# Rebalanced decode score units, earlier sample-row loads, and second-block routing spread through the first value phase

A Trainium2 kernel in raw Bass, reviewed for correctness before it was run.

## The reference

~~~python
import math
import jax, jax.numpy as jnp
from jax import lax
import numpy as np
D_MODEL = 1024
BATCH = 1
SEQ = 512
DEPTH = 1
DEC_BATCH = 8
DEC_SEQ = 1
PAST_LEN = 4096
PAGE_SIZE = 128
MLA_HEADS = 8
MLA_NOPE = 64
MLA_ROPE = 32
MLA_V = 64
KV_RANK = 128
ROPE_THETA = 10000.0
FOX_HEADS = 8
FOX_DIM = 64
D_MIX = MLA_HEADS * MLA_V + FOX_HEADS * FOX_DIM
Q_BLOCK = 128
SPLITS = (MLA_HEADS * MLA_NOPE, MLA_HEADS * MLA_ROPE, KV_RANK, MLA_ROPE,
          FOX_HEADS * FOX_DIM, FOX_HEADS * FOX_DIM, FOX_HEADS * FOX_DIM, FOX_HEADS)
D_IN_PROJ = MLA_HEADS * (MLA_NOPE + MLA_ROPE) + KV_RANK + MLA_ROPE + 3 * FOX_HEADS * FOX_DIM + FOX_HEADS
PEER_HEADS = 8
PEER_KEYS = 128
PEER_EXPERTS = PEER_KEYS * PEER_KEYS
PEER_DKEY = 256
PEER_TOPK = 16
PEER_BLOCK = 128
NORM_EPS = 1e-6
NEG_INF = -1e30
kernel_name = 'hybrid_mla_fox_peer_step'
def rmsnorm(x, g):
    x32 = x.astype(jnp.float32)
    y = x32 * lax.rsqrt(jnp.mean(x32 * x32, axis=-1, keepdims=True) + NORM_EPS)
    return (y * g.astype(jnp.float32)).astype(x.dtype)
def rope(x, pos):
    half = MLA_ROPE // 2
    inv = jnp.power(ROPE_THETA, -jnp.arange(half, dtype=jnp.float32) / half)
    ang = pos.astype(jnp.float32)[:, None] * inv
    if x.ndim == 4:
        ang = ang[:, None, :]
    cos, sin = jnp.cos(ang), jnp.sin(ang)
    x32 = x.astype(jnp.float32)
    x1, x2 = x32[..., :half], x32[..., half:]
    return jnp.concatenate([x1 * cos - x2 * sin, x1 * sin + x2 * cos], axis=-1).astype(x.dtype)
def causal_block_attention(q_parts, k_parts, v, q_pos, k_pos, scale, c_q=None, c_k=None):
    B, T, H, _ = q_parts[0].shape
    qb = min(Q_BLOCK, T)
    nb = T // qb
    def blocks(a):
        return jnp.swapaxes(a.reshape((B, nb, qb) + a.shape[2:]), 0, 1)
    xs = (tuple(blocks(q) for q in q_parts), q_pos.reshape(nb, qb))
    if c_q is not None:
        xs = xs + (blocks(c_q),)
        ck = jnp.transpose(c_k, (0, 2, 1))[:, :, None, :]
    def one_block(args):
        qs, pos = args[0], args[1]
        s = None
        for qi, ki in zip(qs, k_parts):
            spec = 'bqhd,bsd->bhqs' if ki.ndim == 3 else 'bqhd,bshd->bhqs'
            term = jnp.einsum(spec, qi, ki, preferred_element_type=jnp.float32)
            s = term if s is None else s + term
        s = s * scale
        if c_q is not None:
            s = s + jnp.transpose(args[2].astype(jnp.float32), (0, 2, 1))[..., None] - ck
        mask = k_pos[None, :] <= pos[:, None]
        s = jnp.where(mask[None, None], s, NEG_INF)
        p = jax.nn.softmax(s, axis=-1)
        return jnp.einsum('bhqs,bshd->bqhd', p.astype(v.dtype), v)
    out = lax.map(one_block, xs)
    return jnp.swapaxes(out, 0, 1).reshape(B, T, H, v.shape[-1])
def token_mixers(xn, past, w_in, b_forget, g_q_nope, g_q_pe, g_ckv, g_k_pe, w_ukv, g_k_nope,
                 g_fox_q, g_fox_k, g_out_mla, g_out_fox, w_o):
    B, T, _ = xn.shape
    n_past = 0 if past is None else past[0].shape[1]
    pos = n_past + jnp.arange(T, dtype=jnp.int32)
    proj = jnp.einsum('btd,de->bte', xn, w_in)
    split_points = np.cumsum(SPLITS)[:-1].tolist()
    q_nope, q_pe, ckv, kpe, fq, fk, fv, f_logit = jnp.split(proj, split_points, axis=-1)
    q_nope = rmsnorm(q_nope.reshape(B, T, MLA_HEADS, MLA_NOPE), g_q_nope)
    q_pe = rope(rmsnorm(q_pe.reshape(B, T, MLA_HEADS, MLA_ROPE), g_q_pe), pos)
    ckv = rmsnorm(ckv, g_ckv)
    kpe = rope(rmsnorm(kpe, g_k_pe), pos)
    fq = rmsnorm(fq.reshape(B, T, FOX_HEADS, FOX_DIM), g_fox_q)
    fk = rmsnorm(fk.reshape(B, T, FOX_HEADS, FOX_DIM), g_fox_k)
    fv = fv.reshape(B, T, FOX_HEADS, FOX_DIM)
    logf = jax.nn.log_sigmoid((f_logit + b_forget).astype(jnp.float32))
    if past is None:
        ckv_all, kpe_all, fk_all, fv_all, logf_all = ckv, kpe, fk, fv, logf
    else:
        p_ckv, p_kpe, p_fk, p_fv, p_logf = past
        ckv_all = jnp.concatenate([p_ckv, ckv], axis=1)
        kpe_all = jnp.concatenate([p_kpe, kpe], axis=1)
        fk_all = jnp.concatenate([p_fk, fk], axis=1)
        fv_all = jnp.concatenate([p_fv, fv], axis=1)
        logf_all = jnp.concatenate([p_logf.astype(jnp.float32), logf], axis=1)
    S = n_past + T
    k_pos = jnp.arange(S, dtype=jnp.int32)
    kv = jnp.einsum('bsr,re->bse', ckv_all, w_ukv).reshape(B, S, MLA_HEADS, MLA_NOPE + MLA_V)
    k_nope = rmsnorm(kv[..., :MLA_NOPE], g_k_nope)
    v_mla = kv[..., MLA_NOPE:]
    o_mla = causal_block_attention((q_nope, q_pe), (k_nope, kpe_all), v_mla, pos, k_pos,
                                   (MLA_NOPE + MLA_ROPE) ** -0.5)
    c = jnp.cumsum(logf_all.astype(jnp.float32), axis=1)
    o_fox = causal_block_attention((fq,), (fk_all,), fv_all, pos, k_pos, FOX_DIM ** -0.5,
                                   c_q=c[:, n_past:], c_k=c)
    mixed = jnp.concatenate([rmsnorm(o_mla.reshape(B, T, MLA_HEADS * MLA_V), g_out_mla),
                             rmsnorm(o_fox.reshape(B, T, FOX_HEADS * FOX_DIM), g_out_fox)], axis=-1)
    out = jnp.einsum('bte,ed->btd', mixed, w_o)
    return out, (ckv, kpe, fk, fv, logf)
def peer_ffn(xn, w_peer_q, peer_sub_keys, peer_u, peer_v):
    B, T, D = xn.shape
    N = B * T
    n_blocks = -(-N // PEER_BLOCK)
    pad = n_blocks * PEER_BLOCK - N
    xf = jnp.pad(xn.reshape(N, D), ((0, pad), (0, 0))).reshape(n_blocks, PEER_BLOCK, D)
    def one_block(xb):
        q = jnp.einsum('td,de->te', xb, w_peer_q).reshape(PEER_BLOCK, PEER_HEADS, 2, PEER_DKEY // 2)
        s = jnp.einsum('thpc,hpkc->thpk', q, peer_sub_keys, preferred_element_type=jnp.float32)
        top_s, top_i = lax.top_k(s, PEER_TOPK)
        cand_s = (top_s[:, :, 0, :, None] + top_s[:, :, 1, None, :]).reshape(PEER_BLOCK, PEER_HEADS, PEER_TOPK * PEER_TOPK)
        cand_i = (top_i[:, :, 0, :, None] * PEER_KEYS + top_i[:, :, 1, None, :]).reshape(PEER_BLOCK, PEER_HEADS, PEER_TOPK * PEER_TOPK)
        best_s, best_pos = lax.top_k(cand_s, PEER_TOPK)
        expert = jnp.take_along_axis(cand_i, best_pos, axis=-1)
        gate = jax.nn.softmax(best_s, axis=-1)
        u = peer_u[expert]
        act = jax.nn.gelu(jnp.einsum('thkd,td->thk', u, xb, preferred_element_type=jnp.float32), approximate=False)
        return jnp.einsum('thk,thkd->td', (gate * act).astype(peer_v.dtype), peer_v[expert])
    y = lax.map(one_block, xf).reshape(n_blocks * PEER_BLOCK, D)[:N]
    return y.reshape(B, T, D).astype(xn.dtype)
def decoder_layer(x, past, g_attn, w_in, b_forget, g_q_nope, g_q_pe, g_ckv, g_k_pe, w_ukv, g_k_nope,
                  g_fox_q, g_fox_k, g_out_mla, g_out_fox, w_o, g_ffn, w_peer_q, peer_sub_keys, peer_u, peer_v):
    mix, rows = token_mixers(rmsnorm(x, g_attn), past, w_in, b_forget, g_q_nope, g_q_pe, g_ckv, g_k_pe,
                             w_ukv, g_k_nope, g_fox_q, g_fox_k, g_out_mla, g_out_fox, w_o)
    h = x + mix
    y = h + peer_ffn(rmsnorm(h, g_ffn), w_peer_q, peer_sub_keys, peer_u, peer_v)
    return y, rows
def setup_inputs(seed: int = 0) -> dict:
    key = jax.random.key(seed)
    k = jax.random.split(key, 32)
    f32 = jnp.float32
    def nrm(i, shape, scale):
        return scale * jax.random.normal(k[i], shape, f32)
    def gain(i, shape):
        return 1.0 + 0.1 * jax.random.normal(k[i], shape, f32)
    n_pages = PAST_LEN // PAGE_SIZE
    n_used = DEC_BATCH * n_pages
    n_pool = n_used + n_used // 4
    page_table = jax.random.permutation(k[7], n_pool)[:n_used].reshape(DEC_BATCH, n_pages).astype(jnp.int32)
    pool = (DEPTH, n_pool, PAGE_SIZE)
    return {
        'x_prompt': nrm(0, (BATCH, SEQ, D_MODEL), 1.0),
        'x_sample': nrm(1, (DEC_BATCH, DEC_SEQ, D_MODEL), 1.0),
        'cache_mla_latent': nrm(2, pool + (KV_RANK,), 1.0),
        'cache_mla_kpe': nrm(3, pool + (MLA_ROPE,), 1.0),
        'cache_fox_k': nrm(4, pool + (FOX_HEADS, FOX_DIM), 1.0),
        'cache_fox_v': nrm(5, pool + (FOX_HEADS, FOX_DIM), 1.0),
        'cache_fox_logf': jax.nn.log_sigmoid(3.0 + jax.random.normal(k[6], pool + (FOX_HEADS,), f32)),
        'page_table': page_table,
        'g_attn': gain(8, (DEPTH, D_MODEL)),
        'w_in': nrm(9, (DEPTH, D_MODEL, D_IN_PROJ), D_MODEL ** -0.5),
        'b_forget': jnp.linspace(1.0, 6.0, FOX_HEADS, dtype=f32)[None, :] + nrm(10, (DEPTH, FOX_HEADS), 0.1),
        'g_q_nope': gain(11, (DEPTH, MLA_NOPE)),
        'g_q_pe': gain(12, (DEPTH, MLA_ROPE)),
        'g_ckv': gain(13, (DEPTH, KV_RANK)),
        'g_k_pe': gain(14, (DEPTH, MLA_ROPE)),
        'w_ukv': nrm(15, (DEPTH, KV_RANK, MLA_HEADS * (MLA_NOPE + MLA_V)), KV_RANK ** -0.5),
        'g_k_nope': gain(16, (DEPTH, MLA_NOPE)),
        'g_fox_q': gain(17, (DEPTH, FOX_DIM)),
        'g_fox_k': gain(18, (DEPTH, FOX_DIM)),
        'g_out_mla': gain(19, (DEPTH, MLA_HEADS * MLA_V)),
        'g_out_fox': gain(20, (DEPTH, FOX_HEADS * FOX_DIM)),
        'w_o': nrm(21, (DEPTH, D_MIX, D_MODEL), D_MIX ** -0.5),
        'g_ffn': gain(22, (DEPTH, D_MODEL)),
        'w_peer_q': nrm(23, (DEPTH, D_MODEL, PEER_HEADS * PEER_DKEY), D_MODEL ** -0.5),
        'peer_sub_keys': nrm(24, (DEPTH, PEER_HEADS, 2, PEER_KEYS, PEER_DKEY // 2), (PEER_DKEY // 2) ** -0.5),
        'peer_u': nrm(25, (DEPTH, PEER_EXPERTS, D_MODEL), D_MODEL ** -0.5),
        'peer_v': nrm(26, (DEPTH, PEER_EXPERTS, D_MODEL), PEER_HEADS ** -0.5),
    }
def reference(x_prompt, x_sample, cache_mla_latent, cache_mla_kpe, cache_fox_k, cache_fox_v, cache_fox_logf,
              page_table, g_attn, w_in, b_forget, g_q_nope, g_q_pe, g_ckv, g_k_pe, w_ukv, g_k_nope,
              g_fox_q, g_fox_k, g_out_mla, g_out_fox, w_o, g_ffn, w_peer_q, peer_sub_keys, peer_u, peer_v):
    def gather(cache):
        g = cache[page_table]
        return g.reshape((g.shape[0], g.shape[1] * g.shape[2]) + g.shape[3:])
    y_prompt, y_sample = x_prompt, x_sample
    prompt_rows, sample_rows = [], []
    for l in range(DEPTH):
        lw = (g_attn[l], w_in[l], b_forget[l], g_q_nope[l], g_q_pe[l], g_ckv[l], g_k_pe[l], w_ukv[l],
              g_k_nope[l], g_fox_q[l], g_fox_k[l], g_out_mla[l], g_out_fox[l], w_o[l], g_ffn[l],
              w_peer_q[l], peer_sub_keys[l], peer_u[l], peer_v[l])
        y_prompt, rows_p = decoder_layer(y_prompt, None, *lw)
        past = (gather(cache_mla_latent[l]), gather(cache_mla_kpe[l]), gather(cache_fox_k[l]),
                gather(cache_fox_v[l]), gather(cache_fox_logf[l]))
        y_sample, rows_s = decoder_layer(y_sample, past, *lw)
        prompt_rows.append(rows_p)
        sample_rows.append(rows_s)
    lat_p, kpe_p, fk_p, fv_p, lf_p = [jnp.stack([r[i] for r in prompt_rows]) for i in range(5)]
    lat_s, kpe_s, fk_s, fv_s, lf_s = [jnp.stack([r[i] for r in sample_rows]) for i in range(5)]
    return (y_prompt, y_sample, lat_p, kpe_p, fk_p, fv_p, lf_p, lat_s, kpe_s, fk_s, fv_s, lf_s)
_drawn_inputs = setup_inputs
def setup_inputs(seed=0):
    import zlib
    import numpy as np
    out = dict(_drawn_inputs(seed))
    spreads = {}
    factors = {}
    for name, (base, spread) in spreads.items():
        noise = np.random.default_rng([zlib.crc32(name.encode()), seed]).standard_normal(out[name].shape)
        drawn = base * np.exp(spread * noise) if base else spread * noise
        out[name] = __import__('jax').numpy.asarray(drawn.astype(out[name].dtype))
    for name, factor in factors.items():
        out[name] = (out[name] * factor).astype(out[name].dtype)
    return out
~~~

## The kernel before

This version passed the check below.

Parts that the change does not touch are left out, as marked.

~~~python
from contextlib import ExitStack
import numpy as np
import concourse.bass as bass
from concourse import mybir
ALU = mybir.AluOpType
ACT = mybir.ActivationFunctionType
AX = mybir.AxisListType
F32 = mybir.dt.float32
U32 = mybir.dt.uint32
I32 = mybir.dt.int32
P = 128
D = 1024
DC = D // P
T = 512
NB = T // P
BD = 8
PAST = 4096
PAGE = 128
NPG = PAST // PAGE
H = 8
NOPE = 64
RP = 32
VD = 64
R = 128
FD = 64
KM = NOPE + RP
KF = FD + 2
QW = H * (KM + KF)
WIN = 2472
PHEADS = 8
NHP = 2 * PHEADS
TOPK = 16
SLOTS = PHEADS * TOPK
EPS = 1e-6
S_MLA = float(KM) ** -0.5
S_FOX = float(FD) ** -0.5
NEG = -1e30
RING = 8
KU = 4
NU = 2 * NPG
NCH = 8
CW = PAST // NCH
K_U1, K_V1, K_U2, K_V2 = range(0, 17), range(17, 32), range(32, 60), range(60, 64)
S_U, S_V = 106, 119
V_V2, V_U3 = range(0, 17), range(17, NPG)
HPG = [4, 2, 1, 1]
NG = [16 // m for m in HPG]
GB = [sum(NG[:b]) for b in range(NB)]
NGROUPS = sum(NG)
TAIL_QPE, TAIL_CKV, TAIL_KPE, TAIL_F = 0, 256, 384, 416
TAIL = 424
G_QN, G_QPE, G_CKV, G_KPE, G_KN, G_FQ, G_FK, G_BF = 0, 64, 96, 224, 256, 320, 384, 448
GS = 456
C_ID, C_MASK, C_TRI, C_ONES, C_COS, C_SIN, C_DIM, C_IOTA, C_END = 0, 128, 256, 384, 512, 592, 672, 706, 722
E_HM, E_BT, E_B, E_VE, E_PAR, E_MOD, E_END = 0, 256, 384, 392, 1416, 1418, 1420
def build(nc, x_prompt, x_sample, w_in, w_k, w_v, w_kT, w_o, w_q, sub_keys, gains, g_cols, g_ffn, consts, dec_consts,
          pages, page_rows, kt_pool, kpe_pool, vn_pool, logf_pool, peer_u, peer_v,
          y_prompt, y_sample, lat_p, kpe_p, fk_p, fv_p, lf_p, lat_s, kpe_s, fk_s, fv_s, lf_s):
    ctx = ExitStack()
    with ctx:
        def sb(name, shape, dt=F32):
            return ctx.enter_context(nc.sbuf_tensor(name, shape, dt))
        def sem(name):
            return ctx.enter_context(nc.semaphore(name))
        h_dram = nc.dram_tensor("h_scratch", (NB * P + BD, D), F32, kind="Internal").ap()
        qs_dram = nc.dram_tensor("q_scratch", (BD, QW), F32, kind="Internal").ap()
        ks_dram = nc.dram_tensor("k_scratch", (BD, QW), F32, kind="Internal").ap()
        vs_dram = nc.dram_tensor("v_scratch", (BD, H * FD), F32, kind="Internal").ap()
        cs_dram = nc.dram_tensor("c_scratch", (BD, R), F32, kind="Internal").ap()
        KB = 256
        arena = sb("arena", [P, 184 * KB])
        def part(kib, n):
            a = int(kib * KB)
            return arena[:, a:a + n]
        KT = part(0, 16 * T).rearrange("p (h t) -> p h t", h=16)
        V = part(32, NB * D).rearrange("p (b n) -> p b n", b=NB)
        QT = [part(48 + 8 * b, 16 * P).rearrange("p (h t) -> p h t", h=16) for b in range(NB)]
# ... lines 78 to 104 left out
        SA = part(0, PAST)
        CB = part(16, 2 * 3 * CW).rearrange("p (i k n) -> p i k n", i=2, k=3)
# ... lines 107 to 118 left out
        KS = part(0, QW)[0:BD, :]
        QK = part(5.25, 16 * KM)[0:BD, :]
        QN = part(11.5, 1024)[0:BD, :]
        QS = part(16, QW)[0:BD, :]
# ... lines 123 to 125 left out
        WO_S = [16, 20, 24, 32, 36, 40, 44, 48]
        wo_s = [part(k, D) for k in WO_S]
        WQ_S = [160, 168, 176, 0, 8, 52, 60, 144]
# ... lines 129 to 143 left out
        LG = part(168, PAST)
# ... lines 145 to 148 left out
        QKB = [7, 5, 6, 7, 5, 6, 7, 5]
        KVB = [5, 5, 5, 5, 2]
        OPB = [5, 6, 6, 6]
        XB = [5, 2, 2, 2]
        RB = [[4, 5, 6, 4], [4, 5, 2, 3], [4, 5, 2, 3], [4, 5, 2, 3]]
# ... lines 154 to 187 left out
        ps = ctx.enter_context(nc.psum_tensor("ps", [P, 8, 512], F32))
# ... lines 189 to 193 left out
        PT = [x.rearrange("p (i n) -> p i n", i=2) for x in [hb[:, :]] + [part(172, 1024)] * 3]
# ... lines 195 to 256 left out
        xn2_done = sem("xn2_done")
        q_ps = sem("q_ps")
        q_done = sem("q_done")
        qr_done = sem("qr_done")
# ... lines 261 to 273 left out
        w_done = sem("w_done")
        w_ps = sem("w_ps")
        W_done = sem("W_done")
        y_done = sem("y_done")
        dm_done = sem("dm_done")
        s_mT = sem("s_mT")
        s_h = sem("s_h")
        s_gT = sem("s_gT")
        ssk_in = sem("ssk_in")
        gates_done = sem("gates_done")
        oL_done = sem("oL_done")
        oLT_ps = sem("oLT_ps")
        v_step = sem("v_step")
        a_step = sem("a_step")
        dec_in = sem("dec_in")
        k_in = [sem(f"k_in{i}") for i in range(KU)]
        k_used = sem("k_used")
        n_ps = sem("n_ps")
        sqd_done = sem("sqd_done")
        sqd_used = sem("sqd_used")
        abr_done = sem("abr_done")
        dq_done = sem("dq_done")
        d_ps = sem("d_ps")
        chunk_r0 = sem("chunk_r0")
        chunk_done = sem("chunk_done")
        lg_gathered = sem("lg_gathered")
        dq_in = sem("dq_in")
        s_sum = sem("s_sum")
        s_op = sem("s_op")
        s_xn = sem("s_xn")
        s_tr = sem("s_tr")
# ... lines 305 to 329 left out
        ROWS = [P] * NB + [BD]
        SBLK = NB
        PROJ_ORDER = [3, 2, 4, 0, 1]
        ORDER = [SBLK] + list(range(NB))
        def k_landed(n):
            r = n // KU + 1
            return 128 * r if n < NU else 128 * (NU // KU) + 64 * (r - NU // KU)
        def gcol(i):
            return 32 * (i % 4) + i // 4
        LAST_ROWS = []
        for k in range(P):
# ... lines 341 to 345 left out
        def row_of(kind, k):
            return 2 * P * (NB - 1) + P + LAST_ROWS.index((kind, k))
        def v_row(b, k):
            return 2 * P * b + P + k if b < NB - 1 else row_of("token", k)
        @block.sync
        def _(sp):
# ... lines 352 to 365 left out
            def store_rows(t):
# ... lines 367 to 375 left out
                sp.dma_start(outs[1], rp9[0:n, 8, :]).then_inc(rows_out, 16)
                kf = Kk[0:n, H * KM:].rearrange("p (h d) -> p h d", h=H)
                sp.dma_start(outs[2].rearrange("t (h d) -> t h d", h=H), kf[:, :, 0:FD]).then_inc(rows_out, 16)
                sp.dma_start(outs[3], fv).then_inc(rows_out, 16)
                sp.dma_start(outs[4], lf[0:n, b, :]).then_inc(rows_out, 16)
                if b == SBLK:
                    sp.dma_start(qs_dram, Qk[0:n, :]).then_inc(s_rows, 16)
                    sp.dma_start(ks_dram, Kk[0:n, :]).then_inc(s_rows, 16)
                    sp.dma_start(vs_dram, Vs[0:n, :]).then_inc(s_rows, 16)
                    sp.dma_start(cs_dram, ckvn[0:n, :]).then_inc(s_rows, 16)
# ... lines 386 to 407 left out
            sp.dma_start(h_dram[0:P, :], h_of[0]).then_inc(h_stored[0], 16)
            sp.wait_ge(q_ps, 1)
            load_wq_quarter(2)
            sp.wait_ge(q_ps, 2)
            load_wq_quarter(3)
            store_rows(4)
# ... lines 414 to 418 left out
            sp.dma_start(hb[:, :], x_prompt[3 * P:4 * P, :]).then_inc(x_in, 16)
            for b in (1, 2):
                sp.wait_ge(h_made, b + 1)
                sp.dma_start(h_dram[b * P:(b + 1) * P, :], h_of[b]).then_inc(h_stored[b], 16)
            sp.wait_ge(o_ps, NGROUPS)
            for c in (0, 1, 2, 3, 4, 5, 7):
                sp.dma_start(wq[:, c, :], w_q[:, c, :]).then_inc(wq_in, 16)
            sp.wait_ge(xn2_done, 3)
            sp.wait_ge(h_stored[1], 16)
            sp.wait_ge(h_stored[2], 16)
            sp.dma_start(wq[:, 6, :], w_q[:, 6, :]).then_inc(wq_in, 16)
            sp.wait_ge(op_ps, NB)
            sp.dma_start(skT, sub_keys).then_inc(sk_late_in, 16)
            sp.wait_ge(h_made, NB)
            sp.dma_start(h_dram[3 * P:4 * P, :], h_of[3]).then_inc(h_stored[3], 16)
            sp.wait_ge(sc_done, 4 * NB)
            sp.dma_start(dcon, dec_consts).then_inc(dec_in, 16)
            sp.dma_start(wkd, w_k).then_inc(dec_in, 16)
            sp.dma_start(wkTd, w_kT).then_inc(dec_in, 16)
            sp.dma_start(QS, qs_dram).then_inc(dec_in, 16)
            sp.dma_start(KS, ks_dram).then_inc(dec_in, 16)
            sp.dma_start(prow, page_rows).then_inc(dec_in, 16)
            sp.wait_ge(const2_in, 16 * 4)
            def load_unit(n):
                i, par, slot = n // 2 % NPG, n % 2, n % KU
                if n >= KU:
                    sp.wait_ge(k_used, n - KU + 1)
                for j in range(4):
                    e = i * 8 + par * 4 + j
                    pg = sp.value_load(ptab[0:1, e:e + 1], min_val=0, max_val=kt_pool.shape[0] - 1)
                    src = kt_pool if n < NU else vn_pool
                    sp.dma_start(kbuf[:, slot, j, :], src[bass.ds(pg, 1), :, :]
                                 .rearrange("a p n -> p (a n)")).then_inc(k_in[slot], 16)
                    if n < NU:
                        sp.dma_start(kpb[32 * j:32 * j + RP, slot, :], kpe_pool[bass.ds(pg, 1), :, :]
                                     .rearrange("a p n -> p (a n)")).then_inc(k_in[slot], 16)
# ... lines 455 to 483 left out
        def _(pool):
            def gather(table, index, q):
                pool.indirect_dma_start(ring[:, q % RING, :], None, table,
                                        bass.IndirectOffsetOnAxis(ap=index, axis=0)).then_inc(g[q % RING], 16)
            pool.wait_ge(q_ps, 4)
            def gather_logf(i):
                if i == 0:
# ... lines 491 to 496 left out
            for b in range(NB):
                if b:
                    pool.wait_ge(top_done, b + 1)
                for k in range(SLOTS):
                    if b == 0 and k % 32 == 0:
                        if k < 96:
                            pool.wait_ge(top_part, k // 32 + 1)
# ... lines 504 to 548 left out
        def _(act):
            steps = [0, 0, 0]
            LN_EXP = "natural_log_exp_and_others"
            act.preload_act_table_set(LN_EXP)
            def step(ins):
                steps[0] += 1
                ins.then_inc(a_step, 1)
                act.wait_ge(a_step, steps[0])
            def rms(n, hi, lo=0):
                steps[1] += 1
                act.wait_ge(rms_in, steps[1])
                step(nc.scalar.activation(lnv[0:n, lo:hi], ssv[0:n, lo:hi], ACT.Ln))
                nc.scalar.activation(r0v[0:n, lo:hi], lnv[0:n, lo:hi], ACT.Exp, scale=-0.5).then_inc(rms_out, 1)
            def x_squares(t):
                m = ROWS[ORDER[t]]
# ... lines 564 to 679 left out
            def copy_rows(b, i):
                act.wait_ge(q_ps, 4 * b + i + 1)
                nc.scalar.activation(qrows[:, 512 * i:512 * i + 512], ps[:, RB[b][i], :], ACT.Copy).then_inc(qr_done, 1)
            def copy_queries(b, i):
                if b == 0:
                    act.wait_ge(q_ps, i + 1)
                else:
                    act.wait_ge(qt_ps, 4 * (b - 1) + i + 1)
# ... lines 688 to 731 left out
            rms(P, 1)
            def route_copies(b):
                if b > 1:
                    copy_xT(b)
# ... lines 736 to 762 left out
            def close_tile(s):
                c, t = s // 4, s % 4
                act.wait_ge(sqd_used, 8 * (s + 1))
                if c >= 2 and t == 0:
                    act.wait_ge(chunk_done, c - 1)
                nc.scalar.activation(CB[:, c % 2, :, t * P:(t + 1) * P],
                                     ps[:, 4 + s % 2, 0:3 * P].rearrange("p (k n) -> p k n", k=3),
                                     ACT.Copy).then_inc(abr_done, 1)
                if t == 3:
                    act.wait_ge(abr_done, s + 1)
                    step(nc.scalar.activation(r0d[:, c % 2, :], CB[:, c % 2, 2, :], ACT.Ln, bias=dsm[:, 43:44],
                                              scale=1.0 / NOPE))
                    nc.scalar.activation(r0d[:, c % 2, :], r0d[:, c % 2, :], ACT.Exp,
                                         scale=-0.5).then_inc(chunk_r0, 1)
            def score_units(units):
                for n in units:
                    for q in range(4):
# ... lines 780 to 782 left out
                            act.wait_ge(sqd_used, m - 3)
                        nc.scalar.activation(squares[m % 4], ps[:, 2 + m % 2, :], ACT.Square).then_inc(sqd_done, 1)
                        if q == 1 and n % 2 == 0 and n != units[0]:
                            close_tile(n // 2 - 1)
                if units[-1] % 2:
                    close_tile(units[-1] // 2)
            def copy_probabilities(tiles):
                for s in tiles:
                    act.wait_ge(pd_ps, s + 2)
                    if s >= 2:
                        act.wait_ge(k_used, NU + 2 * s - 2)
                    nc.scalar.activation(pTd[:, s % 2, :], ps[:, 2 + s % 2, 0:P], ACT.Copy).then_inc(pd_done, 1)
            route_copies(1)
            gelu(0)
            load_h(0)
            gate_exp(1)
            route_copies(2)
            store_y(0)
            route_copies(3)
            act.wait_ge(dq_done, 1)
            act.wait_ge(d_ps, 1)
            nc.scalar.activation(qTd, ps[:, 6, 0:64].rearrange("p (c b) -> p c b", c=8), ACT.Copy)
            nc.scalar.activation(qpT8, ps[:, 6, 64:128].rearrange("p (c b) -> p c b", c=8), ACT.Copy).then_inc(d_sb, 1)
            score_units(K_U1)
            gelu(1)
            load_h(1)
            score_units(K_V1)
            gate_exp(2)
            score_units(K_U2[:4])
            store_y(1)
            score_units(K_U2[4:])
            gelu(2)
            load_h(2)
            score_units(K_V2)
            gate_exp(3)
            act.wait_ge(soft_max, 1)
# ... lines 819 to 853 left out
        def _(dve):
            count = {"step": 0, "rms": 0, "ssq": 0, "sq": 0}
            V_ = nc.vector
            def after(ins):
                count["step"] += 1
                ins.then_inc(v_step, 1)
                return count["step"]
            def step(ins):
                dve.wait_ge(v_step, after(ins))
            def rms(n, hi, lo=0):
                count["rms"] += 1
                dve.wait_ge(rms_out, count["rms"])
# ... lines 866 to 878 left out
            def bc(ap, n, h, d):
                return ap.unsqueeze(2).to_broadcast([n, h, d])
            def gb(a, n, h, d):
                return gs[0:n, a:a + d].unsqueeze(1).to_broadcast([n, h, d])
            dve.wait_ge(const_in, 16 * 3)
# ... lines 884 to 945 left out
            def queries_and_keys(t):
# ... lines 947 to 953 left out
                step(V_.tensor_reduce(ssv[0:n, 16:24], heads(s[0:n, 1024:1536], n), AX.X, ALU.add))
                V_.tensor_scalar(ssv[0:n, 0:24], ssv[0:n, 0:24], 1.0 / NOPE, EPS, ALU.mult, ALU.add).then_inc(rms_in, 1)
                rms(n, 24)
                V_.tensor_scalar(rv[0:n, 0:8], rv[0:n, 0:8], S_MLA, None, ALU.mult)
# ... lines 958 to 969 left out
                if b == SBLK:
                    V_.memset(q3f[0:n, :, FD + 1:FD + 2], 0.0)
                    V_.memset(k3f[0:n, :, FD:FD + 1], 0.0).then_inc(qk_done, 1)
                    return
                dve.wait_ge(c_ps, b + 1)
                cc = ps[:, 7, 256:256 + H].unsqueeze(2)
                V_.tensor_copy(q3f[:, :, FD + 1:FD + 2], cc)
                V_.tensor_scalar(k3f[:, :, FD:FD + 1], cc, -1.0, None, ALU.mult).then_inc(qk_done, 1)
            def copy_heads(b):
                for gi in range(1, 8, 2):
# ... lines 980 to 1066 left out
            def top16_of_two(two):
# ... lines 1068 to 1074 left out
                for i, (v, pos, src, rest) in enumerate(two):
                    dve.wait_ge(v_step, c[i])
                    c[i] = after(V_.max(v[:, 8:16], rest))
                for i, (v, pos, src, rest) in enumerate(two):
                    dve.wait_ge(v_step, c[i])
                    c[i] = after(V_.max_index(pos[:, 8:16], v[:, 8:16], rest))
                dve.wait_ge(v_step, c[1])
            def top_subkeys(b, scores, lo, hi):
                n = ROWS[b]
                for hp in range(lo, hi, 2):
                    top16_of_two([(topv[0:n, hp + i, :], topi[0:n, hp + i, :], scores(hp + i),
                                   mrep[0:n, i * P:(i + 1) * P]) for i in range(2)])
            def top_experts(b, lo=0, heads=PHEADS, done=top_done, between=None):
                n = ROWS[b]
                hp, m = slice(2 * lo, 2 * (lo + heads)), TOPK * heads
                own = slice(TOPK * lo, TOPK * lo + m)
                big = sc[0:n, b % 3, hp, :].rearrange("p g k -> p (g k)")
                b4 = big.rearrange("p (h a c) -> p h a c", h=heads, a=TOPK)
# ... lines 1093 to 1095 left out
                at = topi[0:n, hp].rearrange("p a b -> p (a b)")
                pos, hi = at[:, 0:m], at[:, m:2 * m]
                fpos = mrep[0:n, :].rearrange("p (i x) -> p i x", i=2)[:, :, 0:m]
                best = gate[0:n, b % 2, own]
# ... lines 1100 to 1110 left out
                if between:
                    between()
                step(V_.tensor_scalar(hi, pos, 4, None, ALU.logical_shift_right))
                V_.tensor_copy(fpos[:, 0, :], hi)
                step(V_.tensor_scalar(pos, pos, 15, None, ALU.bitwise_and))
                step(V_.tensor_copy(fpos[:, 1, :], pos))
                for i, dst in enumerate((eidf[0:n, own], fpos[:, 0, :])):
                    step(V_.tensor_tensor(b3, fpos[:, i, :].unsqueeze(2).to_broadcast([n, m, TOPK]), iota,
                                          ALU.is_equal))
# ... lines 1120 to 1123 left out
            def open_gates(b):
                n = ROWS[b]
                g3 = gate[0:n, b % 2, :].rearrange("p (h k) -> p h k", h=PHEADS)
                step(V_.tensor_copy(fz[0:n, 0, :].unsqueeze(2), g3[:, :, 0:1]))
                V_.tensor_tensor(g3, g3, bc(fz[0:n, 0, :], n, PHEADS, TOPK), ALU.subtract).then_inc(gexp_in, 1)
            def finish_gates(b):
                n = ROWS[b]
                g3 = gate[0:n, b % 2, :].rearrange("p (h k) -> p h k", h=PHEADS)
                dve.wait_ge(gexp_out, b + 1)
                step(V_.tensor_reduce(fz[0:n, 1, :], g3, AX.X, ALU.add))
                step(V_.reciprocal(fz[0:n, 2, :], fz[0:n, 1, :]))
                V_.tensor_tensor(g3, g3, bc(fz[0:n, 2, :], n, PHEADS, TOPK), ALU.mult).then_inc(gates_done, 1)
            def scores_of(b):
                return lambda hp: sc[:, b % 3, hp, :]
            def copy_idxT(b):
                n = ROWS[b]
                dve.wait_ge(idx_ps, b + 1)
                V_.tensor_copy((idxT if b < NB else idxS)[:, 0:n], ps[:, 7, 0:n]).then_inc(idxT_done, 1)
            def decode_queries_1():
                dve.wait_ge(dec_in, 96)
                m3 = heads(QK[:, 0:H * KM], BD)
                f3 = heads(QK[:, H * KM:H * KM + 512], BD)
                qm, km = heads(QS[:, 0:H * KM], BD), heads(KS[:, 0:H * KM], BD)
                qf, kf = heads(QS[:, H * KM:QW], BD), heads(KS[:, H * KM:QW], BD)
                V_.tensor_tensor(m3, qm, km, ALU.mult)
                step(V_.tensor_tensor(f3, qf[:, :, 0:FD], kf[:, :, 0:FD], ALU.mult))
                V_.tensor_reduce(dsm[0:BD, 8:16], m3, AX.X, ALU.add)
                V_.tensor_reduce(dsm[0:BD, 0:8], f3, AX.X, ALU.add)
                V_.tensor_copy(dsm[0:BD, 16:24], lf[0:BD, SBLK, :])
                V_.memset(dsm[0:BD, 24:32], 0.0)
                V_.memset(dsm[:, 43:44], EPS)
                V_.tensor_copy(heads(QN[:, 0:512], BD), qf[:, :, 0:FD])
                V_.tensor_tensor(heads(QN[:, 512:1024], BD), qm[:, :, 0:NOPE], gb(G_KN, BD, H, NOPE), ALU.mult)
                V_.memset(qz, 0.0)
                V_.memset(qpz, 0.0)
                V_.memset(qbd, 0.0).then_inc(dq_done, 1)
                dve.wait_ge(dq_done, 1)
                for i in range(2):
                    m = dsm[0:BD, 64 + 128 * i:192 + 128 * i].rearrange("p (b r) -> p b r", b=BD)
                    last = V_.tensor_tensor(m, dcon[0:BD, E_BT:E_BT + P].rearrange("p (b r) -> p b r", b=BD),
                                            dsm[0:BD, 16 * i:16 * i + 16].unsqueeze(1).to_broadcast([BD, BD, 16]),
                                            ALU.mult)
                last.then_inc(dq_in, 1)
            def decode_queries_2():
                dve.wait_ge(d_sb, 1)
                for half in range(2):
                    hs_ = slice(64 * half, 64 * half + 64)
                    last = V_.tensor_copy(qbd[hs_, :, 8 * half:8 * half + 8], qTd[hs_, 4:8, :])
# ... lines 1172 to 1191 left out
                last.then_inc(dq_done, 1)
            def u_dots(b, lo, hi, between):
                for k in range(lo, hi):
                    for f in between.get(k, []):
                        f()
# ... lines 1197 to 1200 left out
                    V_.tensor_tensor_reduce(rows, rows, x, 1.0, 0.0, ALU.mult, ALU.add,
                                            acc[:, k:k + 1]).then_inc(u_used, 1)
            def u_phase(b, between, first=0, last=None):
                u_dots(b, first, SLOTS, between)
                if last:
                    last()
# ... lines 1207 to 1212 left out
                V_.tensor_copy(Wd, ps[:, 7, 0:P].rearrange("p (j c) -> p j c", j=4)).then_inc(W_done, 1)
            def add_y(b):
                dve.wait_ge(v_used, P * (b + 1))
                dve.wait_ge(h_in, 16 * (b + 1))
# ... lines 1217 to 1220 left out
            def zero_W():
                dve.wait_ge(op_ps, NB)
                step(V_.memset(W32[:, :, :, :].rearrange("p j c m -> p (j c m)"), 0.0))
            def combine_chunk(c):
                dve.wait_ge(chunk_r0, c + 1)
                A, B, R2, r0 = CB[:, c % 2, 0, :], CB[:, c % 2, 1, :], CB[:, c % 2, 2, :], r0d[:, c % 2, :]
# ... lines 1227 to 1247 left out
            def soften_2():
# ... lines 1249 to 1256 left out
                V_.tensor_copy(pself, ps[0:BD, 2, 256:384]).then_inc(dq_done, 1)
            def log_gate_rows():
                step(V_.tensor_copy(lgf, prow))
                step(V_.tensor_scalar(lgf, lgf, 16.0, dcon[:, E_MOD:E_MOD + 1], ALU.mult, ALU.add))
# ... lines 1261 to 1271 left out
            def attend(b, gi):
# ... lines 1273 to 1279 left out
                elif gi == 3:
                    mixture_scale(b - 1)
                elif gi == 5 and b == 3:
                    h_mean(1)
                elif gi == 6 and b == 2:
                    mixture_gain(1)
                elif gi == 7 and b == 3:
                    norm2(1)
                    mixture_gain(2)
# ... lines 1289 to 1310 left out
            u_dots(0, 46, 47, {})
            top_experts(0, 4, 2, top_part, lambda: attend(3, 3))
            attend(3, 4)
            for gi in range(5, 7):
# ... lines 1315 to 1323 left out
            mixture(3)
            u_dots(0, 79, 80, {})
            mixture_mean()
            keys_of_two(3, 1)
            mixture_scale(3)
            u_dots(0, 80, 81, {})
            h_mean(2)
            top_experts(0, 6, 2, top_done, lambda: (norm2(2), mixture_gain(3)))
            open_gates(0)
            beside_dots = {95: [lambda: add_x(3)], 97: [lambda: h_mean(3)], 99: [lambda: norm2(3)],
                           112: [lambda: finish_gates(0)], 119: [lambda: copy_idxT(0)]}
            u_phase(0, beside_dots, 81, zero_W)
            top_subkeys_of(1)
            top_experts(1)
            open_gates(1)
            u_phase(1, {8: [lambda: add_y(0)], 30: [lambda: copy_idxT(1)], 38: [lambda: finish_gates(1)],
                        54: [decode_queries_1], 60: [decode_queries_2], 66: [log_gate_rows]})
            combine_chunk(0)
            top_subkeys_of(2)
            top_experts(2)
            open_gates(2)
            combine_chunk(1)
            combine_chunk(2)
            u_phase(2, {4: [lambda: decays(0)], 6: [lambda: combine_chunk(3)], 8: [lambda: add_y(1)],
                        16: [lambda: copy_idxT(2)], 32: [lambda: finish_gates(2)], 46: [lambda: combine_chunk(4)],
                        56: [lambda: decays(1), total_decay], 78: [lambda: combine_chunk(5)],
                        112: [lambda: combine_chunk(6)]})
            top_subkeys_of(3)
            top_experts(3)
            open_gates(3)
            combine_chunk(7)
            soften_1()
            soften_2()
            u_phase(3, {8: [lambda: add_y(2)], 16: [lambda: copy_idxT(3)], 32: [lambda: finish_gates(3)]})
            dve.wait_ge(k_used, 4 * NPG)
            step(V_.scalar_tensor_tensor(oX, ps[:, 4, :], dsm[:, 41:42], dcon[:, E_VE:E_VE + 512], ALU.mult, ALU.mult))
# ... lines 1360 to 1383 left out
            dve.wait_ge(s_sc, 1)
            top_subkeys(SBLK, lambda hp: ps[0:BD, 2 + hp // 4, P * (hp % 4):P * (hp % 4) + P], 0, 16)
            top_experts(SBLK)
            open_gates(SBLK)
            finish_gates(SBLK)
            copy_idxT(SBLK)
            V_.tensor_copy(dsm[:, 56:64], ps[:, 7, 8:16]).then_inc(s_gT, 1)
            for k in range(BD):
# ... lines 1392 to 1407 left out
        def _(pe):
            T_ = nc.tensor
# ... lines 1410 to 1484 left out
            def turn(b, gi):
                G = GB[b] + gi
# ... lines 1487 to 1497 left out
            def values(b, gi):
                G = GB[b] + gi
# ... lines 1500 to 1512 left out
            def turn_mixture(b):
# ... lines 1514 to 1516 left out
                transposes(mx[b], (6, 7), P, m_tr)
            def project_out(b, lo=0, hi=2 * DC):
                if lo == 0:
                    pe.wait_ge(mixT_done, b + 1)
# ... lines 1521 to 1601 left out
            heads_turned(2)
            beside = [[lambda: scores(0, 0)],
                      [lambda: turn(0, 0), lambda: scores(0, 1)],
                      [lambda: values(0, 0), lambda: turn(0, 1), lambda: scores(0, 2)],
                      [lambda: values(0, 1), lambda: turn(0, 2), lambda: scores(0, 3)],
                      [lambda: values(0, 2), lambda: turn(0, 3)],
                      [lambda: values(0, 3)]]
            for m in range(4 * 5):
                c, i = 4 + m // 5, PROJ_ORDER[m % 5]
                if m % 3 == 0 and m // 3 < len(beside):
                    for f in beside[m // 3]:
                        f()
# ... lines 1614 to 1623 left out
            expand_latents(NB)
            def turn_rows(b):
                pe.wait_ge(xn2_done, b + 1)
                if b > 1:
                    pe.wait_ge(sc_done, 4 * b)
                transposes(xn2[:, b, :], (XB[b], XB[b] + 1), P, tr_ps)
            def queries(i, lo, hi):
                if i == 0:
                    pe.wait_ge(xnT2_done, 1)
                    pe.wait_ge(sk_in, 16)
                if i == 3:
                    pe.wait_ge(sc_done, 1)
                pe.wait_ge(wq_first_in[i], 16)
                for hp in range(lo, hi):
                    for c in range(DC):
                        last = T_.matmul(ps[:, RB[0][i], P * hp:P * hp + P],
                                         wq_quarter[i % 2][:, c, P * hp:P * hp + P], xT2[:, c * P:(c + 1) * P],
                                         start=(c == 0), stop=(c == DC - 1))
                if hi == 4:
                    last.then_inc(q_ps, 1)
            def query_rows(b, i):
                if i == 0:
                    pe.wait_ge(xnT2_done, b + 1)
                    pe.wait_ge(wq_in, 16 * DC)
                for c in range(DC):
                    last = T_.matmul(ps[:, RB[b][i], :], xT2[:, c * P:(c + 1) * P], wq[:, c, 512 * i:512 * i + 512],
                                     start=(c == 0), stop=(c == DC - 1))
                last.then_inc(q_ps, 1)
            def turn_queries(b, i):
                pe.wait_ge(qr_done, 4 * (b - 1) + i + 1)
                for hp in range(4 * i, 4 * i + 4):
                    last = T_.transpose(ps[:, RB[b][i], P * (hp % 4):P * (hp % 4) + P], qrows[:, P * hp:P * hp + P],
                                        ident)
                last.then_inc(qt_ps, 1)
            def subkey_scores(b, i):
                pe.wait_ge(q_done, 4 * b + i + 1)
                if b == 1 and i == 0:
                    pe.wait_ge(sk_late_in, 16)
                for hp in range(4 * i, 4 * i + 4):
                    last = T_.matmul(ps[:, RB[b][i], P * (hp % 4):P * (hp % 4) + P], (qpT if b else qpT_first)[:, hp, :],
                                     (skT if b else skT_first)[:, hp, :], start=True, stop=True)
                last.then_inc(sc_ps, 1)
            turn_rows(0)
            queries(0, 0, 4)
            queries(1, 0, 1)
            subkey_scores(0, 0)
            queries(1, 1, 4)
            queries(2, 0, 1)
            subkey_scores(0, 1)
            queries(2, 1, 4)
            queries(3, 0, 1)
            subkey_scores(0, 2)
            queries(3, 1, 4)
            subkey_scores(0, 3)
            turn_heads(3, range(8))
            heads_turned(3)
            scores(1, 0)
            order = [(b, gi) for b in range(1, NB) for gi in range(NG[b])]
            for x, (b, gi) in enumerate(order):
                if x + 1 < len(order):
                    scores(*order[x + 1])
                turn(b, gi)
                if x:
                    values(*order[x - 1])
                if b > 1 and gi == 4:
                    turn_mixture(b - 1)
                if b > 1 and 7 <= gi < 15:
                    project_out(b - 1, 2 * (gi - 7), 2 * (gi - 7) + 2)
            values(*order[-1])
            turn_rows(1)
            turn_mixture(3)
            project_out(3)
# ... lines 1696 to 1703 left out
            def turn_w(b):
                pe.wait_ge(w_done, b + 1)
                pe.wait_ge(idxT_done, b + 1)
                T_.transpose(ps[:, 7, 0:P], acc[:, :], ident).then_inc(w_ps, 1)
            def v_phase(b, between={}, beside=None):
                pe.wait_ge(W_done, b + 1)
                if b:
# ... lines 1711 to 1838 left out
            def value_units(tiles):
                for s in tiles:
                    value_unit(2 * s)
                    value_unit(2 * s + 1)
            def step_beside(units, first, k):
                i, o = (k - first) // 8, (k - first) % 8
                if 0 <= i < len(units) and o % 2 == 0:
                    score_step(units[i], o // 2, i > 0)
                if k == P - 1:
                    end_unit(units[-1])
            def route(b):
                if b > 1:
                    turn_rows(b)
                query_rows(b, 0)
                query_rows(b, 1)
                turn_queries(b, 0)
                query_rows(b, 2)
                turn_queries(b, 1)
                if b == 1:
                    turn_idx(0)
                subkey_scores(b, 0)
                query_rows(b, 3)
                turn_queries(b, 2)
                subkey_scores(b, 1)
                turn_queries(b, 3)
                subkey_scores(b, 2)
                subkey_scores(b, 3)
            def late_scores(k):
                i, o = k // 8, k % 8
                if i < len(K_V2) and o % 2 == 0:
                    score_step(K_V2[i], o // 2, i > 0)
                if k == 8 * len(K_V2):
                    end_unit(K_V2[-1])
            route(1)
            turn_w(0)
            v_phase(0)
            route(2)
            turn_idx(1)
            route(3)
            turn_decode_queries()
            absorb_decode_queries()
            pe.wait_ge(dq_done, 2)
            score_units(K_U1)
            turn_w(1)
            v_phase(1, {}, lambda k: step_beside(K_V1, 8, k))
            turn_idx(2)
            score_units(K_U2)
            turn_w(2)
            values_at = {60 + 2 * i: lambda v=2 * V_V2[0] + i: value_unit(v) for i in range(2 * len(V_V2))}
            v_phase(2, {56: open_values, **values_at}, late_scores)
            turn_idx(3)
            value_units(V_U3)
# ... lines 1891 to 1906 left out
            def project_s(i):
# ... lines 1908 to 1913 left out
                if i == 1:
                    last.then_inc(s_op, 1)
            def queries_s(lo, hi):
                if lo == 0:
                    pe.wait_ge(s_xT, 1)
                    pe.wait_ge(swq_in, 16 * DC)
                for c in range(lo, hi):
                    for j in range(4):
                        last = T_.matmul(ps[32 * j:32 * j + BD, 6, :], xTs[:, c, :], wq_s[c][:, 512 * j:512 * j + 512],
                                         start=(c == 0), stop=(c == DC - 1), tile_position=(0, 32 * j),
                                         skip_group_check=True)
                if hi == DC:
                    last.then_inc(s_q, 1)
            def turn_queries_s():
# ... lines 1928 to 1971 left out
_OUTS = [
# ... lines 1973 to 1975 left out
_FLAT = [(T, D), (BD, D), (T, R), (T, RP), (T, H * FD), (T, H * FD), (T, H),
         (BD, R), (BD, RP), (BD, H * FD), (BD, H * FD), (BD, H)]
_NAMES = ["y_prompt", "y_sample", "lat_p", "kpe_p", "fk_p", "fv_p", "lf_p", "lat_s", "kpe_s", "fk_s", "fv_s", "lf_s"]
# ... lines 1979 to 2042 left out
def kernel(**inputs):
# ... lines 2044 to 2047 left out
    args = {k: nc.dram_tensor(k, a.shape, mybir.dt.from_np(a.dtype), kind="ExternalInput").ap()
            for k, a in arrays.items()}
    for name, shape in zip(_NAMES, _FLAT):
        args[name] = nc.dram_tensor(name, shape, F32, kind="ExternalOutput").ap()
# ... lines 2052 to 2055 left out
~~~

## The change

The change fills idle time on the tensor engine and the DMA queue. Routing of block 2 is cut into fifteen pieces that run between the rows of `v_phase(0)`, and the scalar engine serves those copies before `gate_exp(1)`. The sample's query and key rows get their own semaphore and load as soon as the last routing projection has read `wq`, so the vector engine can start the decode work earlier in `u_phase(1)`. More score units then run before the second value phase, with `combine_chunk(0)` moved inside `u_phase(1)` to free a chunk buffer in time.

~~~diff
--- before.py
+++ after.py
@@ -39,9 +39,9 @@
 KU = 4
 NU = 2 * NPG
 NCH = 8
 CW = PAST // NCH
-K_U1, K_V1, K_U2, K_V2 = range(0, 17), range(17, 32), range(32, 60), range(60, 64)
+K_U1, K_V1, K_U2, K_V2 = range(0, 20), range(20, 35), range(35, 60), range(60, 64)
 S_U, S_V = 106, 119
 V_V2, V_U3 = range(0, 17), range(17, NPG)
 HPG = [4, 2, 1, 1]
 NG = [16 // m for m in HPG]
@@ -285,8 +285,9 @@
         oLT_ps = sem("oLT_ps")
         v_step = sem("v_step")
         a_step = sem("a_step")
         dec_in = sem("dec_in")
+        dec_rows_in = sem("dec_rows_in")
         k_in = [sem(f"k_in{i}") for i in range(KU)]
         k_used = sem("k_used")
         n_ps = sem("n_ps")
         sqd_done = sem("sqd_done")
@@ -430,14 +431,15 @@
             sp.wait_ge(op_ps, NB)
             sp.dma_start(skT, sub_keys).then_inc(sk_late_in, 16)
             sp.wait_ge(h_made, NB)
             sp.dma_start(h_dram[3 * P:4 * P, :], h_of[3]).then_inc(h_stored[3], 16)
+            sp.wait_ge(q_ps, 4 * NB)
+            sp.dma_start(QS, qs_dram).then_inc(dec_rows_in, 16)
+            sp.dma_start(KS, ks_dram).then_inc(dec_rows_in, 16)
             sp.wait_ge(sc_done, 4 * NB)
             sp.dma_start(dcon, dec_consts).then_inc(dec_in, 16)
             sp.dma_start(wkd, w_k).then_inc(dec_in, 16)
             sp.dma_start(wkTd, w_kT).then_inc(dec_in, 16)
-            sp.dma_start(QS, qs_dram).then_inc(dec_in, 16)
-            sp.dma_start(KS, ks_dram).then_inc(dec_in, 16)
             sp.dma_start(prow, page_rows).then_inc(dec_in, 16)
             sp.wait_ge(const2_in, 16 * 4)
             def load_unit(n):
                 i, par, slot = n // 2 % NPG, n % 2, n % KU
@@ -794,10 +796,10 @@
                     nc.scalar.activation(pTd[:, s % 2, :], ps[:, 2 + s % 2, 0:P], ACT.Copy).then_inc(pd_done, 1)
             route_copies(1)
             gelu(0)
             load_h(0)
+            route_copies(2)
             gate_exp(1)
-            route_copies(2)
             store_y(0)
             route_copies(3)
             act.wait_ge(dq_done, 1)
             act.wait_ge(d_ps, 1)
@@ -1138,23 +1140,27 @@
             def copy_idxT(b):
                 n = ROWS[b]
                 dve.wait_ge(idx_ps, b + 1)
                 V_.tensor_copy((idxT if b < NB else idxS)[:, 0:n], ps[:, 7, 0:n]).then_inc(idxT_done, 1)
-            def decode_queries_1():
-                dve.wait_ge(dec_in, 96)
+            def decode_rows():
+                dve.wait_ge(dec_rows_in, 32)
                 m3 = heads(QK[:, 0:H * KM], BD)
                 f3 = heads(QK[:, H * KM:H * KM + 512], BD)
                 qm, km = heads(QS[:, 0:H * KM], BD), heads(KS[:, 0:H * KM], BD)
                 qf, kf = heads(QS[:, H * KM:QW], BD), heads(KS[:, H * KM:QW], BD)
                 V_.tensor_tensor(m3, qm, km, ALU.mult)
                 step(V_.tensor_tensor(f3, qf[:, :, 0:FD], kf[:, :, 0:FD], ALU.mult))
+                V_.tensor_copy(heads(QN[:, 0:512], BD), qf[:, :, 0:FD])
+                V_.tensor_tensor(heads(QN[:, 512:1024], BD), qm[:, :, 0:NOPE], gb(G_KN, BD, H, NOPE), ALU.mult)
+            def decode_queries_1():
+                dve.wait_ge(dec_in, 64)
+                m3 = heads(QK[:, 0:H * KM], BD)
+                f3 = heads(QK[:, H * KM:H * KM + 512], BD)
                 V_.tensor_reduce(dsm[0:BD, 8:16], m3, AX.X, ALU.add)
                 V_.tensor_reduce(dsm[0:BD, 0:8], f3, AX.X, ALU.add)
                 V_.tensor_copy(dsm[0:BD, 16:24], lf[0:BD, SBLK, :])
                 V_.memset(dsm[0:BD, 24:32], 0.0)
                 V_.memset(dsm[:, 43:44], EPS)
-                V_.tensor_copy(heads(QN[:, 0:512], BD), qf[:, :, 0:FD])
-                V_.tensor_tensor(heads(QN[:, 512:1024], BD), qm[:, :, 0:NOPE], gb(G_KN, BD, H, NOPE), ALU.mult)
                 V_.memset(qz, 0.0)
                 V_.memset(qpz, 0.0)
                 V_.memset(qbd, 0.0).then_inc(dq_done, 1)
                 dve.wait_ge(dq_done, 1)
@@ -1335,11 +1341,11 @@
             u_phase(0, beside_dots, 81, zero_W)
             top_subkeys_of(1)
             top_experts(1)
             open_gates(1)
-            u_phase(1, {8: [lambda: add_y(0)], 30: [lambda: copy_idxT(1)], 38: [lambda: finish_gates(1)],
-                        54: [decode_queries_1], 60: [decode_queries_2], 66: [log_gate_rows]})
-            combine_chunk(0)
+            u_phase(1, {8: [lambda: add_y(0)], 12: [lambda: copy_idxT(1)], 16: [lambda: finish_gates(1)],
+                        38: [decode_rows], 43: [decode_queries_1], 49: [decode_queries_2], 54: [log_gate_rows],
+                        98: [lambda: combine_chunk(0)]})
             top_subkeys_of(2)
             top_experts(2)
             open_gates(2)
             combine_chunk(1)
@@ -1640,16 +1646,17 @@
                                          wq_quarter[i % 2][:, c, P * hp:P * hp + P], xT2[:, c * P:(c + 1) * P],
                                          start=(c == 0), stop=(c == DC - 1))
                 if hi == 4:
                     last.then_inc(q_ps, 1)
-            def query_rows(b, i):
-                if i == 0:
+            def query_rows(b, i, lo=0, hi=DC):
+                if i == 0 and lo == 0:
                     pe.wait_ge(xnT2_done, b + 1)
                     pe.wait_ge(wq_in, 16 * DC)
-                for c in range(DC):
+                for c in range(lo, hi):
                     last = T_.matmul(ps[:, RB[b][i], :], xT2[:, c * P:(c + 1) * P], wq[:, c, 512 * i:512 * i + 512],
                                      start=(c == 0), stop=(c == DC - 1))
-                last.then_inc(q_ps, 1)
+                if hi == DC:
+                    last.then_inc(q_ps, 1)
             def turn_queries(b, i):
                 pe.wait_ge(qr_done, 4 * (b - 1) + i + 1)
                 for hp in range(4 * i, 4 * i + 4):
                     last = T_.transpose(ps[:, RB[b][i], P * (hp % 4):P * (hp % 4) + P], qrows[:, P * hp:P * hp + P],
@@ -1868,12 +1875,19 @@
                 if i < len(K_V2) and o % 2 == 0:
                     score_step(K_V2[i], o // 2, i > 0)
                 if k == 8 * len(K_V2):
                     end_unit(K_V2[-1])
+            def route_beside(b, first, every):
+                pieces = [lambda: turn_rows(b), lambda: query_rows(b, 0, 0, 4), lambda: query_rows(b, 0, 4),
+                          lambda: query_rows(b, 1, 0, 4), lambda: query_rows(b, 1, 4), lambda: turn_queries(b, 0),
+                          lambda: query_rows(b, 2, 0, 4), lambda: query_rows(b, 2, 4),
+                          lambda: (turn_queries(b, 1), subkey_scores(b, 0)), lambda: query_rows(b, 3, 0, 4),
+                          lambda: query_rows(b, 3, 4), lambda: (turn_queries(b, 2), subkey_scores(b, 1)),
+                          lambda: turn_queries(b, 3), lambda: subkey_scores(b, 2), lambda: subkey_scores(b, 3)]
+                return {first + every * i: f for i, f in enumerate(pieces)}
             route(1)
             turn_w(0)
-            v_phase(0)
-            route(2)
+            v_phase(0, route_beside(2, 10, 7))
             turn_idx(1)
             route(3)
             turn_decode_queries()
             absorb_decode_queries()
~~~

## The check

The check is the build for the chip, then a run in the instruction-level simulator with its race detector on. The run must end, and the outputs must be finite and agree with the reference within bounds. The ways it can end:

A. it passes
B. a data race: two accesses to the same memory (SBUF, PSUM or DRAM) that nothing orders, a PSUM bank conflict among them
C. a semaphore race: a wait that different increments can meet, or an increment or clear that is not ordered with a wait and can change what the wait sees
D. deadlock or hang: instructions wait on each other for ever, whether the build finds the cycle, the simulator stops, or the run times out
E. NaN or inf turns up in an output or on the way
F. wrong values: finite, but they differ from the reference by more than the check allows
G. a read of memory that was never written or still holds another tile's data, or an access out of bounds
H. the build refuses the kernel: no space, an operand or instruction that the hardware rules do not allow, or a check of the builder such as low-precision accumulation
I. the chip stops the program with an error

## The review, before the run

**Chunk buffers and the new unit split (first suspicion: deadlock).** `K_U1` now ends at unit 19, so ACT closes tiles 0 to 8 in its loop and tile 9 at the end.
- Tile 8 is chunk 2, t = 0, and waits `chunk_done` 1. With the old DVE order this would hang: `combine_chunk(0)` came after `u_phase(1)`, whose end needs `gelu(1)`, and that follows `K_U1` on ACT.
- The change puts `combine_chunk(0)` at dot 98. It needs only `chunk_r0` 1 (tile 3, closed at unit 8), so there is no cycle.
- `K_V1` = 20..34 closes tiles 10 to 16. Tile 12 waits `chunk_done` 2 and tile 16 waits `chunk_done` 3. DVE reaches `combine_chunk(1)` and `(2)` before `u_phase(2)`, and `(2)` needs tile 11, closed at unit 24.
- `K_U2[:4]` = 35..38 closes 17 and 18. `K_U2[4:]` = 39..59 closes 19 to 29. `K_V2` closes 30 and 31.
- All 32 tiles close once and in order. A split inside a tile (34/35) is not new; 16/17 was one. Tiles 20, 24 and 28 wait on chunks 3, 4 and 5, combined at dots 6, 46 and 78.
- `step_beside(K_V1, 8, k)` still covers 15 units, and its `end_unit` falls at k = 127.

**Routing inside `v_phase(0)`.**
- The piece order equals `route(2)`, including `turn_queries(b, 1)` before `subkey_scores(b, 0)`.
- The last key is 10 + 7·14 = 108, below 128. The values are single callables, as in `v_phase(2)`.
- `query_rows` starts at c = 0, stops at c = 7 and increments `q_ps` only when `hi == DC`, so counts hold.
- Banks are 2 to 5. Value accumulation already coexists with score work in 2 to 5 during `v_phase(1)`, so an open group there is undisturbed.
- `turn_rows(2)` waits `sc_done` 8, given by `route_copies(1)`, which precedes `gelu(0)`.
- ACT now runs `route_copies(2)` before `gate_exp(1)`, so PE does not sit behind DVE's expert selection. The copies write sc slot 2 while DVE works in slot 1 (`b % 3`).

**Early sample rows.**
- `KS` (0 to 5.1 KiB) and `QS` (16 to 21.1 KiB) appear to lie over `wq`; its definition is not shown, but eight 8 KiB slices loaded after attention, with slice 6 held for `h`, fit 0 to 64 KiB.
- `q_ps` reaches 16 only after `query_rows(3, 3)`, the last reader of `wq`. `QK` and `QN` are written after `dec_rows_in` 32, so they inherit that order.
- `dec_rows_in` has two DMAs, hence 32. `dec_in` has four left, hence 64, which covers `prow` for `log_gate_rows`.
- `CB` overwrites `QS` only after ACT waits `dq_done` and `d_ps`. The `QS` reads in `decode_rows` precede the `qbd` memset that raises `dq_done`.
- The `step` after f3 still orders QK before the later reductions. The removed locals are not used in the rest of `decode_queries_1`.

**Moved DVE work.**
- `copy_idxT(1)` at dot 12 follows `add_y(0)` at 8, which waits `v_used` 128, so every gather that reads the old `idxT` has landed. PE issues `turn_idx(1)` straight after `v_phase(0)`.
- `finish_gates(1)` at 16 waits on `gate_exp(1)`, which needs only `open_gates(1)` and route 2.
- At dot 38 the chain is `add_y(0)`, `store_y(0)`, `route_copies(3)`, `q_ps` 16, then the load. Nothing in it needs a later dot.

**Numerics.** The same operations run on the same operands, so nothing changes.

**Least trusted place.** The narrowed `dec_in` total: a wait for 96 left in code not shown would hang. Next is whether anything besides `wq` in 0 to 21 KiB is read between `q_ps` 16 and `sc_done` 16. The visible consumers order themselves through `dq_done`.

Chances: A 85, B 5, C 1, D 5, E 1, F 1, G 1, H 1, I 0.

Forecast: A

## The result

The version passed the check. It also gave the right result on a Trainium2 chip.

## An earlier try

An earlier version of this change deadlocked:

~~~text
DeadlockException: Deadlock detected!
simulate(): machine quiescent with 42 timeline(s) still parked — deadlock:
  core 0 I-10471: parked on SemWait { wait: SyncWait { sync_type: semaphore, id: 195, ant_name: Some("v_used"), wait_mode: sem_ge_imm, wait_value: Some(129), wait_reg: None }, receive_overhead_ns: 8 }
  core 0 I-14333: parked on SemWait { wait: SyncWait { sync_type: semaphore, id: 225, ant_name: Some("chunk_done"), wait_mode: sem_ge_imm, wait_value: Some(1), wait_reg: None }, receive_overhead_ns: 8 }
  core 0 I-14335: parked on DeviceAcquire { device: Engine { engine: Activation, component: WAIT_STAGE }, role: OTHER, parts: DeviceParts { mask: 65535, mode: 0 } }
  core 0 I-17034: parked on SemWait { wait: SyncWait { sync_type: semaphore, id: 196, ant_name: Some("gelu_done"), wait_mode: sem_ge_imm, wait_value: Some(2), wait_reg: None }, receive_overhead_ns: 7 }
  core 0 I-17036: parked on DeviceAcquire { device: Engine { engine: DVE, component: WAIT_STAGE }, role: OTHER, parts: DeviceParts { mask: 65535, mode: 0 } }
[cut]
~~~

From that version to this one:

~~~diff
--- before.py
+++ after.py
@@ -1337,20 +1337,20 @@
             top_experts(0, 6, 2, top_done, lambda: (norm2(2), mixture_gain(3)))
             open_gates(0)
             beside_dots = {95: [lambda: add_x(3)], 97: [lambda: h_mean(3)], 99: [lambda: norm2(3)],
                            112: [lambda: finish_gates(0)], 119: [lambda: copy_idxT(0)]}
             u_phase(0, beside_dots, 81, zero_W)
             top_subkeys_of(1)
             top_experts(1)
             open_gates(1)
             u_phase(1, {8: [lambda: add_y(0)], 12: [lambda: copy_idxT(1)], 16: [lambda: finish_gates(1)],
-                        38: [decode_rows], 43: [decode_queries_1], 49: [decode_queries_2], 54: [log_gate_rows]})
-            combine_chunk(0)
+                        38: [decode_rows], 43: [decode_queries_1], 49: [decode_queries_2], 54: [log_gate_rows],
+                        98: [lambda: combine_chunk(0)]})
             top_subkeys_of(2)
             top_experts(2)
             open_gates(2)
             combine_chunk(1)
             combine_chunk(2)
             u_phase(2, {4: [lambda: decays(0)], 6: [lambda: combine_chunk(3)], 8: [lambda: add_y(1)],
                         16: [lambda: copy_idxT(2)], 32: [lambda: finish_gates(2)], 46: [lambda: combine_chunk(4)],
                         56: [lambda: decays(1), total_decay], 78: [lambda: combine_chunk(5)],
                         112: [lambda: combine_chunk(6)]})
~~~

## Which parts matter

Each of these was run through the same check:

- the change without its part at lines 438 to 799 (from `sp.dma_start(QS, qs_dram).then_inc(dec_in, 16)`) of the kernel before: failed with a data race ("RaceCondition: Single-core race (core 0) / WRITE(arena) without proper synchronization with prior op WRITE(arena) that updates dec_rows_in to 16, but this WRITE only waited on dec_rows_in >= 0. Both are SDMA packets (numbered per (queue, engine) ring, over the whole run, in the order their producers registered them): prior is packets on HWDGE queue of SP (qSPDynamicHW) engines 0,1,2,3,4,5,6,7 (#79 on engine 0); current is packets on HWDGE queue of SP (qSPDynamicHW) engines 0,1,2,3,4,5,6,7 (#84 on engine 0): same ring (engine 0), but no packet from #79 up")

## Why

**The chunk buffers and the larger first unit range.** This is the place where an earlier try decides.
- ACT runs `score_units(K_U1)` before `gelu(1)`. With `K_U1` = 0..19, unit 18 calls `close_tile(8)`. There c = 2 and t = 0, so `act.wait_ge(chunk_done, c - 1)` waits for 1.
- In the earlier try DVE ran all of `u_phase(1)` and only then `combine_chunk(0)`.
- The report has one wait parked on `chunk_done` at 1, beside a parked Activation instruction. Another is parked on `gelu_done` at 2, beside a parked DVE instruction.
- ACT's waiter stands before `gelu(1)`. DVE's `gelu_done` wait stands before `combine_chunk(0)`. Each engine held what the other needed.
- The parked `v_used` wait at 129 is a consequence. Row 129 is the first of `v_phase(1)`, which waits `W_done` 2, raised at the end of `u_phase(1)`.

In the kernel before, `K_U1` ended at unit 16 and closed tile 7 last, so tile 8 fell after `gelu(1)`. The only difference from the deadlocked try to this version is that `combine_chunk(0)` moved from after `u_phase(1)` to its dot 98. It waits `chunk_r0` 1, which tile 3 gives at unit 8, before ACT needs `chunk_done`.

The dot also must not be too early. PE's `score_units(K_U1)` follows `pe.wait_ge(dq_done, 2)`, and `decode_queries_2`, which raises that second count, sits at dot 49. A `combine_chunk(0)` ahead of it would close another cycle (not run).

**Later chunks.** Tile 12 (unit 26) needs `combine_chunk(1)` and tile 16 (unit 34) needs `combine_chunk(2)`. Both belong to `K_V1`, after `gelu(1)`, and DVE combines both before `u_phase(2)`. Tiles 20, 24 and 28 need chunks 3, 4 and 5, which sit at dots 6, 46 and 78.

**The sample rows.** The new loads stand behind `sp.wait_ge(q_ps, 4 * NB)`. Each block gives `q_ps` four counts, so 16 comes only after `query_rows(3, 3)`, the last read of `wq` in routing. The guard `if hi == DC:` keeps that true. Without it the split calls of block 2 would count eight, and `q_ps` would reach 16 before `route(3)` (not run).

**One load each.** The run that kept the old loads failed with a data race. The rows were then loaded twice, and the report says the later write "only waited on dec_rows_in >= 0". SP never waits on `dec_rows_in`, and sharing a ring did not order the writes. Removing the old lines is therefore part of correctness, as are the new totals of 32 and 64.

**Readers.** `decode_rows` waits 32. Its QK products are closed by the `step` on f3, and its reads of QS precede the memset that raises `dq_done`. ACT waits that count before its score work writes CB, which starts at the same 16 KiB.

**Routing beside `v_phase(0)`.** The fifteen pieces keep the order of `route(2)`, with keys 10 to 108. `turn_rows(2)` waits `sc_done` 8, so `xT2` is free. ACT's `route_copies(2)` needs nothing that follows `gate_exp(1)`.

**Not settled.** The removed part spans both the old loads and the ACT reordering, and its failure names only the loads, so no run shows whether the reordering is needed. The overlap of `wq` with QS and KS, the banks of `v_phase` and any wait between the `qs_dram` store and its load lie in lines left out; the pass covers them only as a whole.

## On a chip

The result line says this version also gave the right result on a Trainium2 chip, so for that run nothing about correctness is left open. Nothing shown gives its speed, or whether the reordering filled the idle time it aimed at.

## The review in hindsight

The forecast was right, and the deciding step was counting tiles under the new ranges: "Tile 8 is chunk 2, t = 0, and waits `chunk_done` 1. With the old DVE order this would hang". The earlier try hung in exactly that way, with `chunk_done` at 1 and `gelu_done` at 2. The review also checked the other side, that `combine_chunk(0)` at dot 98 needs only tile 3.

The place it trusted least, an unseen wait for 96 on `dec_in`, turned out harmless.

One real gap remains. The section on the early rows asks who still reads the SBUF bytes underneath, but not what orders the `qs_dram` and `ks_dram` stores, counted on `s_rows`, before a load that now comes earlier. No wait on `s_rows` is among the lines shown, and the loads moved ahead only of the `sc_done` wait and three other loads; the review said neither. The version under review issues each of these loads once, so the double load that failed in the run with the old loads left in was not a fault it had to find.

## What to carry to other kernels

When work moves across a phase boundary on one engine, recount which double-buffer waits now fall before that boundary, and check that the engine which frees the buffer does so before it waits on the same boundary. When a DMA is moved to an earlier place, make sure the old issue is gone: the Trainium skill's page "DMA: Bandwidth & Descriptors" says that DMAs on one engine are not ordered by their queue, and a double load here was reported as a race. When a producer is split into pieces, keep one semaphore count per whole, raised by the piece that finishes last, since waits elsewhere are written for the old total.
